# A change to a kernel

A Trainium2 kernel in raw Bass. Each change is traced through the code before it is run; then its result is given, and at the end why.

## The inputs

From the reference program:

~~~python
D_MODEL = 1024
BATCH = 1
SEQ = 256
DEPTH = 2
N_A_LAYERS = DEPTH // 2
N_B_LAYERS = DEPTH - N_A_LAYERS
PLE_DIM = 256
D_FF = 2816
EPS = 1e-6
N_SUBNORMS = 8
MLSTM_HEADS = 4
MLSTM_DV = D_MODEL // MLSTM_HEADS
MLSTM_DK = MLSTM_DV // 2
MLSTM_CHUNK = 128
MLSTM_QK_W = MLSTM_HEADS * MLSTM_DK
MLSTM_IN = 2 * MLSTM_QK_W + 2 * D_MODEL + 2 * MLSTM_HEADS
DIFF_HEAD_DIM = 64
DIFF_HEADS = D_MODEL // (2 * DIFF_HEAD_DIM)
Q_BLOCK = 128
DEPTH_2 = 1
D_CONV = D_MODEL
CONV_WIDTH = 3
N_HEADS = 16
HEAD_DIM = 64
D_ATTN = N_HEADS * HEAD_DIM
ATTN_PATTERNS = ((128, 1), (512, 4), (2048, 16))
QB = 128
IN_COLS = 4 * D_CONV + 4 * D_ATTN + 2 * D_MODEL
_drawn_inputs = setup_inputs
def setup_inputs(seed=0):
    out = dict(first_inputs(seed))
    for name, value in second_inputs(seed + 1).items():
        if name != "x":
            out[name + "_2"] = value
    return out
def setup_inputs(seed=0):
    import zlib
    import numpy as np
    out = dict(_drawn_inputs(seed))
    spreads = {}
    factors = {'norm_g_2': 8.0, 'b_merge_2': 42.401, 'final_g_2': 7.35, 'w_out_attn_2': 3.569}
    for name, (base, spread) in spreads.items():
        noise = np.random.default_rng([zlib.crc32(name.encode()), seed]).standard_normal(out[name].shape)
        drawn = base * np.exp(spread * noise) if base else spread * noise
        out[name] = jnp.asarray(drawn.astype(out[name].dtype))
    for name, factor in factors.items():
        out[name] = (out[name] * factor).astype(out[name].dtype)
    return out
~~~

## The kernel

This version passes the check below. Parts that the changes do not touch are left out, as marked.

~~~python
import math
from contextlib import ExitStack
import numpy as np
import concourse.bass as bass
from concourse import mybir
F32 = mybir.dt.float32
F32R = mybir.dt.float32r
BF16 = mybir.dt.bfloat16
I32 = mybir.dt.int32
ALU = mybir.AluOpType
ACT = mybir.ActivationFunctionType
AX = mybir.AxisListType.X
P = 128
TILES = 2
D = 1024
# ... lines 16 to 27 left out
PART = 512
# ... lines 29 to 32 left out
MH, MDK, MDV = 4, 128, 256
DH = 8
LAM0 = 0.8 - 0.6 * math.exp(-0.3)
AH, AD = 16, 64
LCOLS = 3 * P
FFN_SLOTS = 3 * NIT
_N = dict(F0=FFN_SLOTS, MI=12, MO=4, F1=FFN_SLOTS, P0=5, KV=8, F2=FFN_SLOTS, DQ=4, DO=4,
          F3=FFN_SLOTS, P1=5, HI=40, HC=4, HA=4, HO=4)
S = {}
_at = 0
for _k, _v in _N.items():
    S[_k] = _at
    _at += _v
TOTAL = _at
T = {k: i for i, k in enumerate(("F0", "MI", "MO", "F1", "P0", "KV", "F2", "DQ", "DO", "F3", "P1",
                                 "HI", "HC", "HA", "HO"))}
PRE = dict(F0=0, MI=1, F1=2, P0=3, KV=4, F2=4, DQ=5, F3=6, P1=7, HI=8)
# ... lines 50 to 52 left out
GAIN = dict(F0=0, MI=16, F1=32, P0=48, F2=64, DQ=80, F3=96, P1=112, KV=128, HI=136)
CONVW = 144
T_FACTOR = dict(MO=ZS, DO=ZS * (1.0 - LAM0))
H_ORDER = [8, 9, 10, 11, 12, 13, 0, 4, 1, 5, 6, 2, 7, 3, 14, 15, 16, 17, 18, 19]
H_UNIT_NO = {0: 0, 1: 2, 2: 4, 3: 6, 7: 8, 9: 10, 11: 12, 13: 14}
H_PLACE = {0: 0, 1: 1, 2: 0, 3: 1, 6: 0, 7: 0, 8: 1, 9: 1, 10: 0, 11: 0, 12: 1, 13: 1, 14: 0, 15: 1}
H_S_FREE = {2: 1, 3: 3, 6: 5, 8: 7, 10: 9, 12: 11, 14: 13, 15: 15}
H_CONVOLVE = {(9, 0): 0, (9, 1): 1, (10, 0): 2, (10, 1): 3, (11, 0): 4, (12, 0): 5, (12, 1): 6, (13, 0): 7}
# ... lines 61 to 66 stand in the diff
    if j == 2 * PRE["DQ"] and not t:
        return 2 * j - 1
    return 2 * j + t
# ... lines 70 to 84 left out
def program(nc, A, out):
    ctx = ExitStack()
    with ctx:
        def sb(name, shape, dt=F32):
            return ctx.enter_context(nc.sbuf_tensor(name, shape, dt))
        def sem(name):
            return ctx.enter_context(nc.semaphore(name))
        w_raw = sb("w_raw", [P, NRAW, SLOT])
        w_hi = sb("w_hi", [P, NSPL, SLOT], F32R)
# ... lines 94 to 103 stand in the diff
        squares = sb("squares", [P, D], BF16)
        ident = sb("ident", [P, P])
        causal = sb("causal", [P, LCOLS])
        upto = sb("upto", [P, P])
        ones = sb("ones", [P, P])
        last_row = sb("last_row", [P, P])
        gcol = sb("gcol", [P, 168])
        ssq = sb("ssq", [P, 40])
        meansq = sb("meansq", [P, 40])
        zed = sb("zed", [P, 40])
        nt_ = sb("nt_", [P, 16])
        rstd = sb("rstd", [P, 20])
        f_ssq = sb("f_ssq", [P, 4])
        f_stat = sb("f_stat", [P, 8])
        wg_raw = sb("wg_raw", [P, KT, 8])
        wg_hi = sb("wg_hi", [P, KT, 8], F32R)
        wg_lo = sb("wg_lo", [P, KT, 8], F32R)
        rel = sb("rel", [P, LCOLS])
        times = sb("times", [P, LCOLS])
        ARENA = 13856
        arena = sb("arena", [P, ARENA])
        def area(at, *shape):
            n = int(np.prod(shape))
            assert at + n <= ARENA, (at, shape)
            v = arena[:, at:at + n]
            if len(shape) == 2:
                v = v.rearrange("p (a b) -> p a b", a=shape[0])
            if len(shape) == 3:
                v = v.rearrange("p (a b c) -> p a b c", a=shape[0], b=shape[1])
            return v
# ... lines 134 to 172 left out
        h_v = area(0, TILES, D)
        h_kT = area(2048, 8, 256)
        h_qT = area(4096, 8, 256)
        h_o = area(4096, 8, TILES, P)
        h_s = area(6144, 2, TILES, 512)
# ... lines 178 to 187 stand in the diff
        h_m = area(6144, TILES, D)
        f_gain = area(8192, D)
# ... lines 190 to 194 left out
        iota_i = arena[:, 8448:8448 + LCOLS].bitcast(I32)
        iand_i = arena[:, 8832:8832 + 2 * LCOLS].bitcast(I32)
        build = area(9600, 4, LCOLS)
        bg_bc = sb("bg_bc", [P, 8])
        warm_rows = arena[:, 11776:12032].bitcast(BF16)
        acc = ctx.enter_context(nc.psum_tensor("acc", [P, TILES, D], F32))
        gu = ctx.enter_context(nc.psum_tensor("gu", [P, TILES, 512], F32))
        tb = ctx.enter_context(nc.psum_tensor("tb", [P, 2, 512], F32))
# ... lines 203 to 220 left out
        dve_link = sem("dve_link")
# ... lines 222 to 226 left out
        ht_lo_ready = sem("ht_lo_ready")
# ... lines 228 to 259 left out
        def tok(t):
            return slice(t * P, (t + 1) * P)
# ... lines 262 to 284 left out
        def h_rows(n):
            return (hT_hi, hT_lo) if n % 2 else (hE_hi, hE_lo)
# ... lines 287 to 339 left out
        h_pl_ready = sem("h_pl_ready")
        h_scores = sem("h_scores")
# ... lines 342 to 349 stand in the diff
        h_conv = sem("h_conv")
        h_z_ready = sem("h_z_ready")
# ... lines 352 to 359 left out
        def _(sp):
            def small_loads():
                sp.dma_start(rows2[0:8], A["kv_norm"].rearrange("(k c) -> k c", c=P)).then_inc(rows2_landed, 16)
                sp.dma_start(rows2[8:16], A["norm_g_2"][0].rearrange("(k c) -> k c", c=P)
                             ).then_inc(rows2_landed, 16)
                sp.dma_start(rows2[16:40], A["conv_w_2"][0].rearrange("w (k c) -> (w k) c", c=P)
                             ).then_inc(rows2_landed, 16)
                sp.dma_start(p_nat, A["p"][0, 0].rearrange("(t p) c -> p t c", p=P)).then_inc(p_landed, 16)
                sp.dma_start(bg_bc[:], A["mlstm_b_gates"].broadcast_to([P, 8])).then_inc(wg_landed, 16)
                sp.dma_start(wg_raw[:], A["mlstm_w_in"][0].rearrange("(k p) c -> p k c", p=P)[:, :, 3072:3080]
                             ).then_inc(wg_landed, 16)
            def load(slot, halves):
                if slot.turn is None and slot.s == 1:
                    sp.wait_ge(x_landed[0], 16)
                    sp.dma_start(x[:, 1, :], A["x"][0, tok(1), :]).then_inc(x_landed[1], 16)
                if slot.turn is None and slot.s == 2:
                    sp.wait_ge(raw_landed[0], 32)
                if slot.turn is None and slot.s == NRAW:
                    small_loads()
                if slot.turn is None and slot.s == NRAW + 1:
                    sp.dma_start(gain_bc, A["norm_g"][0, 1].rearrange("(o d) -> o d", o=1).broadcast_to([P, D])
                                 ).then_inc(gain_landed, 16)
                if slot.turn is not None or slot.s >= NRAW:
                    sp.wait_ge(lo_ready, slot.count(-NRAW))
                for view, src in halves:
                    sp.dma_start(view, src).then_inc(raw_landed[slot.raw], 16)
            def ffn(name, w_in, w_out):
# ... lines 387 to 401 left out
                with sp.Fori(0, (NIT - 3) // 2) as i:
# ... lines 403 to 407 left out
                a = At(s0 + FFN_SLOTS - 4)
                up(NIT - 1, a, 0)
# ... lines 410 to 416 stand in the diff
                    order = [(c, j) for j in range(2) for c in cols]
                for i, (col, j) in enumerate(order):
                    slot = At(s0 + i)
# ... lines 420 to 425 stand in the diff
                src = w_proj.rearrange("(f p) c -> p f c", p=P)
                load(slot, [(dst[:, f, :], src[:, f, :]) for f in range(2)])
                linear(S[name] + 1, w_gate, (0, 512))
            both = (0, 512)
            ffn("F0", A["w_ffn_in"][0, 0], A["w_ffn_out"][0, 0])
            linear(S["MI"], A["mlstm_w_in"][0], [512 * c for c in range(6)])
            linear(S["MO"], A["mlstm_w_out"][0], both)
            ffn("F1", A["w_ffn_in"][0, 1], A["w_ffn_out"][0, 1])
            ple("P0", A["w_ple_proj"][0], A["w_ple_gate"][0])
            linear(S["KV"], A["w_kv"], [512 * c for c in range(4)])
            ffn("F2", A["w_ffn_in"][1, 0], A["w_ffn_out"][1, 0])
            linear(S["DQ"], A["diff_w_q"][0], both)
# ... lines 438 to 444 stand in the diff
            for t in range(TILES):
                sp.wait_ge(out_ready, t + 1)
                sp.dma_start(out[0, tok(t), 0:512], f_out[:, t, 0:512]).then_inc(out_landed, 16)
                sp.wait_ge(out_half_ready, t + 1)
                sp.dma_start(out[0, tok(t), 512:1024], f_out[:, t, 512:1024]).then_inc(out_landed, 16)
            sp.wait_ge(out_landed, 32 * TILES)
        @block.gpsimd
        def _(pool):
            pool.iota(iota_i[:, 0:P], pattern=[[-1, P]], base=256, channel_multiplier=1).then_inc(iota_ready, 1)
            pool.iota(iota_i[:, P:LCOLS], pattern=[[-1, 2 * P]], base=256 + P,
                      channel_multiplier=1).then_inc(iota_ready, 1)
            pool.memset(ident[:], 0.0).then_inc(ident_ready, 1)
            pool.wait_ge(ident_ready, 1)
            pool.affine_select(out=ident[:], in_=ident[:], compare_op=ALU.not_equal, fill=1.0, base=0,
# ... lines 459 to 466 left out
            pool.affine_select(out=causal[:, P:LCOLS], in_=causal[:, P:LCOLS], compare_op=ALU.is_ge, fill=FAR,
# ... lines 468 to 472 left out
            def subtract(slot):
                pool.wait_ge(hi_ready, slot.count())
                for part in range(SLOT // PART):
                    cols = slice(PART * part, PART * part + PART)
                    ins = pool.tensor_tensor(w_lo[:, slot.spl, cols], w_raw[:, slot.raw, cols],
                                             w_hi[:, slot.spl, cols].bitcast(F32), ALU.subtract)
                ins.then_inc(lo_ready, 1)
            pool.wait_ge(lo_ready, 1)
            subtract(At(1))
            pool.wait_ge(lo_ready, 3)
            for s in range(3, NSPL):
                subtract(At(s))
            pool.wait_ge(wg_split, 1)
            pool.tensor_tensor(wg_lo[:], wg_raw[:], wg_hi[:].bitcast(F32), ALU.subtract).then_inc(wg_split, 1)
            with pool.Fori(0, TOTAL // NSPL - 1) as i:
                for j in range(NSPL):
                    subtract(At(NSPL + j, i))
            for s in range(TOTAL - TOTAL % NSPL, TOTAL):
                subtract(At(s))
        @block.scalar
        def _(act):
# ... lines 494 to 498 left out
            def round_hi(slot):
# ... lines 500 to 502 left out
                nc.scalar.copy(w_hi[:, slot.spl, :], w_raw[:, slot.raw, :]).then_inc(hi_ready, 1)
# ... lines 504 to 506 left out
            def load_gain(row):
                act.dma_start(gain_bc, row.rearrange("(o d) -> o d", o=1).broadcast_to([P, D])
# ... lines 509 to 521 left out
            def t_hi(q, t, halves=(0, 1)):
                for half in halves:
# ... lines 524 to 526 left out
                    if q in GAIN:
                        act.wait_ge(t_scaled, scaled_units(u))
                        nc.scalar.copy(hi, b).then_inc(t_hi_ready, 1)
# ... lines 530 to 535 left out
                    else:
                        nc.scalar.copy(hi, b).then_inc(t_hi_ready, 1)
            def boundary(following, post_sum, between=lambda: None, late=lambda: None):
# ... lines 539 to 549 left out
                if following in ("KV", "HI"):
# ... lines 551 to 562 left out
            def ffn(name, following):
# ... lines 564 to 567 left out
                def iteration(n, a, has_down):
# ... lines 569 to 585 left out
                    if n < NIT - 1:
                        silu(1)
                        if n == 0 and name == "F0":
                            ahead(a)
                            ahead(b)
                            act.wait_ge(wg_landed, 32)
                            nc.scalar.copy(wg_hi[:], wg_raw[:]).then_inc(wg_split, 1)
# ... lines 593 to 599 stand in the diff
                        return
                    def hidden_hi(t):
                        act.wait_ge(ht_in_psum, turned_count(f, n, t))
                        nc.scalar.copy((hT_hi, xT_hi)[t][:, 0:2, tok(t)],
# ... lines 604 to 612 left out
                def skewed_two():
                    def silu(n, t):
# ... lines 615 to 618 left out
                            act.wait_ge(rstd_ready, 2 * m + t + 1)
                        nc.scalar.activation(sg[:, n, :], gu[:, n, 0:CH], ACT.Silu,
# ... lines 621 to 627 stand in the diff
                    ahead(At(s0 + 1))
                    silu(1, 0)
# ... lines 630 to 643 left out
                def by_rows(n, i, a):
# ... lines 645 to 651 left out
                    for j in range(2):
                        act.wait_ge(h_ready, i * 4 + (2 * NIT * f + 2 * n + j + 1))
                        nc.scalar.copy(h_rows(n)[0][:, j, :], up_rows(j)[:, 0:2 * P]).then_inc(row_hi_ready, 1)
# ... lines 655 to 658 left out
            def p_hi(layer):
                act.wait_ge(pt_in_psum, layer + 1)
                nc.scalar.copy(pT_hi[:], (acc[:, 1, 0:512], tb[:, 1, :])[layer].rearrange("p (k c) -> p k c", k=2)
# ... lines 662 to 687 left out
            def mlstm():
# ... lines 689 to 722 left out
                nc.scalar.copy(m_C.rearrange("p (a b) -> p a b", a=2), gu[:]).then_inc(m_state_ready, 1)
# ... lines 724 to 727 left out
                def turned_p(t):
                    act.wait_ge(m_pt_in_psum, t + 1)
                    nc.scalar.copy(m_PT[t], tb[:, t, :]).then_inc(m_pt_ready, 1)
# ... lines 731 to 756 left out
            def diff():
                m, s0 = PRE["DQ"], S["DQ"]
                def evacuate(t, half):
                    act.wait_ge(rstd_ready, 2 * m + t + 1)
                    act.wait_ge((tile0_used, slot_used)[t], s0 + 2 * half + 2)
                    cols = slice(512 * half, 512 * half + 512)
# ... lines 763 to 781 left out
                def turned(i):
# ... lines 783 to 785 left out
                    nc.scalar.copy(difT[:, i % 2, :], tb[:, 1, 0:256]).then_inc(d_dt_ready, 1)
# ... lines 787 to 798 left out
                load_gain(A["norm_g"][1, 3])
# ... lines 800 to 846 left out
            def hybrid():
                m, s0 = PRE["HI"], S["HI"]
                def r(t):
                    return rstd[:, 2 * m + t:2 * m + t + 1]
                def step(k):
                    h = k
                    if h < AH:
                        act.wait_ge(h_negmax, h + 1)
                        at = 0
                        for t in range(TILES):
                            e = h_sc[:, h % 2, at:at + P * (t + 1)]
# ... lines 858 to 869 stand in the diff
                        w = H_UNIT_NO[c] + t
                        act.wait_ge(h_pl_in_psum, w + 1)
                        nc.scalar.copy(dst[:, :, tok(t)], tb[:, 1, :].rearrange("p (k c) -> p k c", k=4)
                                       ).then_inc(h_pl_ready, 1)
                steps = 0
                for c in range(20):
                    for j in range(2):
                        if 2 * c + j >= 2 and c < 18:
# ... lines 878 to 884 stand in the diff
                        act.wait_ge(rstd_ready, 2 * m + 2)
                        for t in range(TILES):
# ... lines 887 to 890 left out
                    if c == 15:
                        act.wait_ge(h_conv, 8)
                        act.dma_start(h_bm, A["b_merge_2"].broadcast_to([P, 2 * D])).then_inc(h_bm_landed, 16)
# ... lines 894 to 901 left out
                for t in range(TILES):
                    act.wait_ge((tile0_used, slot_used)[t], S["HC"])
                    act.wait_ge(h_z_ready, 4)
                    for half in range(2):
                        nc.scalar.copy(xT_hi[:, 4 * half:4 * half + 4, tok(t)],
# ... lines 907 to 912 left out
                act.dma_start(f_gain, A["final_g_2"].rearrange("(o d) -> o d", o=1).broadcast_to([P, D])
# ... lines 914 to 926 left out
                for t in range(TILES):
                    for half in range(2):
                        cols = slice(512 * half, 512 * half + 512)
                        act.wait_ge(x_ready, x_count(8, t, half))
                        nc.scalar.activation(squares[:, cols], x[:, t, cols], ACT.Square,
# ... lines 932 to 937 left out
            def first_hi(part):
                act.wait_ge(raw_landed[0], At(0).raw_count())
                cols = slice(512 * part, 512 * part + 512)
                nc.scalar.copy(w_hi[:, 0, cols], w_raw[:, 0, cols]
                               ).then_inc(first_hi_part if part < 3 else hi_ready, 1)
            act.dma_start(x[:, 0, :], A["x"][0, tok(0), :]).then_inc(x_landed[0], 16)
            act.dma_start(rows1, A["norm_g"].rearrange("l n (k c) -> (l n k) c", c=P)).then_inc(rows1_landed, 16)
# ... lines 945 to 971 left out
            act.dma_start(p_nat, A["p"][1, 0].rearrange("(t p) c -> p t c", p=P)).then_inc(p_landed, 16)
            act.dma_start(lamv, A["diff_lambda"][0].rearrange("(o a) d -> o (a d)", o=1).broadcast_to([P, 256])
                          ).then_inc(d_landed, 16)
            act.dma_start(subln, A["diff_subln"].rearrange("o d -> d o")).then_inc(d_landed, 16)
# ... lines 976 to 999 left out
        def _(dve):
# ... lines 1001 to 1006 left out
            def rsqrt_steps(sums, mean, z, tmp, inv_n, root=None):
                link(v.tensor_scalar(mean, sums, inv_n, EPS, ALU.mult, ALU.add))
                link(v.tensor_scalar(z.bitcast(I32), mean.bitcast(I32), -0.5, MAGIC, ALU.mult, ALU.add))
                for c in (3.0, 12.0, 768.0):
# ... lines 1011 to 1013 left out
                    else:
                        link(v.tensor_tensor(tmp, z, mean, ALU.mult))
                        link(v.tensor_tensor(tmp, tmp, z, ALU.mult))
                        to = z if root is None or c < 768.0 else root
# ... lines 1018 to 1025 left out
            def t_units(q, t, halves=(0, 1), amid=None):
# ... lines 1027 to 1031 left out
                def low(u):
                    half = u % 2
                    dve.wait_ge(t_hi_ready, u + 1)
                    to = (slice(4 * half, 4 * half + 4), tok(t))
# ... lines 1036 to 1041 left out
                    else:
                        v.tensor_tensor(xT_lo[:, to[0], to[1]], b, hi, ALU.subtract).then_inc(t_lo_ready, 1)
# ... lines 1044 to 1057 left out
            def boundary(name, gain_no, weight, last_slot, following, before=None, between=None):
                n = POST[name]
                dve.wait_ge(gain_landed, 16 * gain_no)
                for t in range(TILES):
# ... lines 1062 to 1067 left out
                    for half in range(2):
                        cols = slice(512 * half, 512 * half + 512)
# ... lines 1070 to 1073 left out
                        y = acc[:, t, cols]
                        link(v.scalar_tensor_tensor(y, y, zed[:, i:i + 1], gain_bc[:, cols], ALU.mult, ALU.mult))
                        v.scalar_tensor_tensor(x[:, t, cols], y, weight * ZS, x[:, t, cols],
# ... lines 1077 to 1082 left out
                    elif t and following in ("KV", "HI"):
# ... lines 1084 to 1092 left out
            def ffn(name, gain_no, following):
# ... lines 1094 to 1097 left out
                def by_rows(n, i):
# ... lines 1099 to 1117 left out
                    for j in range(2):
                        dve.wait_ge(row_hi_ready, i * 4 + row_count(f, n, 2, j))
                        ins = v.tensor_tensor(lo[:, j, :], up_rows(j)[:, 0:2 * P], hi[:, j, :].bitcast(F32), ALU.subtract)
                    ins.then_inc(ht_lo_ready, 1)
                def iteration(n):
# ... lines 1123 to 1139 left out
                        hidden(0)
                    if n < NIT - 1:
# ... lines 1142 to 1149 stand in the diff
                        v.tensor_tensor((hT_lo, xT_lo)[t][:, 0:2, tok(t)],
                                        tb[:, t, 0:2 * P].rearrange("p (k c) -> p k c", k=2),
                                        (hT_hi, xT_hi)[t][:, 0:2, tok(t)].bitcast(F32), ALU.subtract
                                        ).then_inc(ht_lo_ready, 1)
# ... lines 1154 to 1156 left out
                def skewed_two():
                    def hidden(n, t):
                        dve.wait_ge(silu_ready, 2 * NIT * f + 2 * t + n + 1)
                        v.scalar_tensor_tensor((hs, hs_next)[n][:, t, :], gu[:, n, CH:2 * CH],
                                               rstd[:, 2 * m + t:2 * m + t + 1], sg[:, n, :], ALU.mult, ALU.mult
# ... lines 1162 to 1169 stand in the diff
                    t_units(name, 1, amid=first_hidden)
                    hidden(1, 0)
# ... lines 1172 to 1189 left out
            def p_lo(layer):
                dve.wait_ge(pt_hi_ready, layer + 1)
                v.tensor_tensor(pT_lo[:], (acc[:, 1, 0:512], tb[:, 1, :])[layer].rearrange("p (k c) -> p k c", k=2),
                                pT_hi[:].bitcast(F32), ALU.subtract).then_inc(pt_lo_ready, 1)
# ... lines 1194 to 1199 left out
            def mlstm():
# ... lines 1201 to 1225 left out
                v.scalar_tensor_tensor(m_lf.rearrange("p (t h) -> p t h", t=2), f, 0.0,
                                       m_l.rearrange("p (t h) -> p t h", t=2), ALU.min, ALU.subtract
# ... lines 1228 to 1230 left out
                link(v.tensor_tensor(m_a.rearrange("p (t h) -> p t h", t=2), li,
                                     m_b.rearrange("p (t h) -> p t h", t=2), ALU.subtract))
                def diag(t):
                    v.tensor_tensor(m_diag.rearrange("p (h c) -> p h c", h=MH),
                                    ident[:].unsqueeze(1).broadcast_to([P, MH, P]),
                                    m_a[:, 4 * t:4 * t + 4].unsqueeze(2).broadcast_to([P, MH, P]),
# ... lines 1237 to 1258 left out
                v.tensor_tensor(m_exp0[:, 4:8], m_a[:, 0:4], m_lrow[:, 4:8], ALU.subtract).then_inc(m_exps, 1)
# ... lines 1260 to 1263 left out
                v.tensor_tensor(m_exp1[:, 4:8], m_prev, m_mx[:, 4:8], ALU.subtract).then_inc(m_exps, 1)
# ... lines 1265 to 1294 left out
                v.reciprocal(m_rden, m_den).then_inc(m_rden_ready, 1)
# ... lines 1296 to 1302 left out
                def gate_gain(c, t):
                    dve.wait_ge(m_o_gate, 2 * (c - 4) + t + 1)
                    cols = slice(512 * (c - 4), 512 * (c - 4) + 512)
# ... lines 1306 to 1311 left out
                for t in range(TILES):
# ... lines 1313 to 1320 left out
                    for h in range(MH):
                        cols = slice(MDV * h, MDV * h + MDV)
# ... lines 1323 to 1331 left out
            def diff():
# ... lines 1333 to 1371 left out
                def normed(t, half):
                    c = 32 + 8 * t + 4 * half
                    cols = slice(512 * half, 512 * half + 512)
                    v.tensor_tensor(qn[:, t, cols].rearrange("p (h c) -> p h c", h=4),
                                    acc[:, t, cols].rearrange("p (h c) -> p h c", h=4),
                                    hstat[:, c:c + 4].unsqueeze(2).broadcast_to([P, 4, P]), ALU.mult
                                    ).then_inc(d_y_ready, 1)
                def lam():
                    dve.wait_ge(d_lamexp, 1)
                    link(v.tensor_scalar(lamp[:, 5:6], lamp[:, 3:4], lamp[:, 2:3], -LAM0, ALU.subtract, ALU.add))
# ... lines 1382 to 1423 left out
            def hybrid():
                m, s0 = PRE["HI"], S["HI"]
# ... lines 1426 to 1430 left out
                def step(k):
                    h = k
# ... lines 1433 to 1439 stand in the diff
                        v.tensor_reduce(st[:, 2:3], s[:, 0:P], AX, ALU.min)
                        v.tensor_reduce(st[:, 3:4], s[:, P:LCOLS], AX, ALU.min).then_inc(h_negmax, 1)
                    h = k - 1
                    if 0 <= h < AH:
                        dve.wait_ge(h_exped, h + 1)
                        s = h_sc[:, h % 2, :]
                        v.tensor_tensor_reduce(s[:, 0:P], s[:, 0:P], times[:, 0:P], 1.0, 0.0, ALU.mult, ALU.add,
# ... lines 1447 to 1460 stand in the diff
                        dve.wait_ge((tile0_used, slot_used)[t], s0 + 2 * c + 2)
                        if c in H_S_FREE:
                            dve.wait_ge(h_pl_in_psum, H_S_FREE[c] + t)
                        s = h_s[:, H_PLACE[c], t, :] if c in H_PLACE else None
                        if c < 2:
                            ins = v.tensor_scalar(s, bank(c, t), r(t), float(AD) ** -0.5, ALU.mult, ALU.mult)
                        elif c < 4 or c in (6, 8):
                            ins = v.tensor_scalar(s, bank(c, t), r(t), None, ALU.mult)
                        elif c < 6:
                            ins = v.tensor_scalar(h_v[:, t, 512 * (c - 4):512 * (c - 4) + 512], bank(c, t), r(t),
# ... lines 1471 to 1499 left out
                steps = 0
                for c in range(18):
# ... lines 1502 to 1508 stand in the diff
                            convolve(H_CONVOLVE[c, j])
# ... lines 1510 to 1516 stand in the diff
                            v.tensor_tensor(o, o, h_s[:, H_PLACE[c], t, :].rearrange("p (k c) -> p k c", k=4),
                                            ALU.mult).then_inc(h_gated, 1)
# ... lines 1519 to 1521 left out
                for t in range(TILES):
                    gate_before_sigmoid(18, t)
                    gate_before_sigmoid(19, t)
                    for half in range(2):
                        dve.wait_ge(t_hi_ready, 4 * T["HC"] + 2 * t + half + 1)
                        at = (slice(4 * half, 4 * half + 4), tok(t))
                        v.tensor_tensor(xT_lo[:, at[0], at[1]], h_zT[:, at[0], at[1]],
                                        xT_hi[:, at[0], at[1]].bitcast(F32), ALU.subtract).then_inc(t_lo_ready, 1)
                dve.wait_ge(h_sig, 4)
                for t in range(TILES):
                    dve.wait_ge((tile0_used, slot_used)[t], S["HC"] + 4)
                    for half, src in enumerate((gu, tb)):
                        cols = slice(512 * half, 512 * half + 512)
                        ins = v.tensor_tensor(h_m[:, t, cols], src[:, t, :], h_gc[:, t, cols], ALU.mult)
# ... lines 1536 to 1544 left out
                for t in range(TILES):
                    z, tmp, mean, part = (f_stat[:, 4 * t + i:4 * t + i + 1] for i in range(4))
                    for half, src in enumerate((gu, tb)):
                        cols = slice(512 * half, 512 * half + 512)
                        dve.wait_ge((tile0_used, slot_used)[t], S["HO"] + 2 * half + 2)
                        v.tensor_tensor(x[:, t, cols], src[:, t, :], x[:, t, cols], ALU.add
                                        ).then_inc(x_ready, 1)
                        dve.wait_ge(x_ready, x_count(8, t, half))
                        v.scalar_tensor_tensor(f_out[:, t, cols], x[:, t, cols], ZS, f_gain[:, cols],
# ... lines 1554 to 1560 left out
                    for c in (3.0, 12.0, 768.0):
                        link(v.tensor_scalar(tmp, z, mean, z, ALU.mult, ALU.mult))
                        ins = v.tensor_scalar(z, tmp, c, z, ALU.subtract, ALU.mult)
# ... lines 1564 to 1569 left out
            def build_tables():
                dve.wait_ge(iota_ready, 2)
                fdist, m4, m16 = (build[:, i, :] for i in range(3))
                v.tensor_scalar(iand_i[:, 0:LCOLS], iota_i, 3, None, ALU.bitwise_and)
                v.tensor_scalar(iand_i[:, LCOLS:2 * LCOLS], iota_i, 15, None, ALU.bitwise_and)
                link(v.tensor_scalar(fdist, iota_i, -256.0, None, ALU.add))
                v.tensor_scalar(m4, iand_i[:, 0:LCOLS], 0.0, None, ALU.is_equal)
                link(v.tensor_scalar(m16, iand_i[:, LCOLS:2 * LCOLS], 0.0, None, ALU.is_equal))
# ... lines 1578 to 1581 left out
                link(v.tensor_tensor(rel[:], m4, fdist, ALU.subtract))
# ... lines 1583 to 1587 left out
            def first_lo():
                for part in range(4):
                    cols = slice(512 * part, 512 * part + 512)
# ... lines 1591 to 1641 left out
        def _(pe):
            mm = nc.tensor.matmul
# ... lines 1644 to 1739 left out
            def ffn(name, following):
                f, s0 = FFN_NO[name], S[name]
                def gate_up_rows(n, i, a):
                    for half in range(2):
                        slot = a.plus(half)
                        pe.wait_ge(lo_ready, slot.count())
                        for part, pair_of in enumerate((gate_rows, up_rows)):
                            if half == 0 and part == 0:
                                pe.wait_ge(h_ready, i * 4 + (2 * NIT * f + 2 * n))
                            if half == 0 and part == 1:
                                pe.wait_ge(ht_lo_ready, i * 2 + ht_count(f, n - 1))
# ... lines 1751 to 1767 left out
                def down_n(n, turn, slot):
                    pe.wait_ge(ht_lo_ready, ht_count(f, n) if turn is None else turn * 2 + ht_count(f, n))
# ... lines 1770 to 1845 left out
                pe.wait_ge(ht_lo_ready, ht_count(f, n - 1))
# ... lines 1847 to 1849 left out
                pe.wait_ge(ht_lo_ready, ht_count(f, n, 0))
# ... lines 1851 to 1854 left out
                down_tile(a.plus(3), xT_hi, xT_lo, 1, False, True, amid=lambda: t_of_x(following, 0, (0,)),
                          low=lambda: pe.wait_ge(ht_lo_ready, ht_count(f, n, 1)))
# ... lines 1857 to 1881 left out
            def mlstm():
# ... lines 1883 to 1904 left out
                def cumulate():
                    pe.wait_ge(m_logf, 1)
                    mm(tb[:, 1, 16:24], upto[:], m_lf, start=True, stop=True).then_inc(m_cum, 1)
                chunk(2, {0: turn_gates, 3: cumulate})
                def spread(t):
# ... lines 1910 to 1912 left out
                    mm(tb[:, 0, :], ones[:], m_diag, start=True, stop=True).then_inc(m_spread, 1)
                chunk(3, {0: lambda: spread(0)})
                pe.wait_ge(m_last_rhs, 1)
                mm(tb[:, 1, 24:32], last_row[:], m_last, start=True, stop=True).then_inc(m_last_in_psum, 1)
# ... lines 1917 to 2129 left out
            def hybrid():
                s0 = S["HI"]
                def step(k):
                    h = k
                    if h < AH and h % 2 == 0:
                        if h == 0:
# ... lines 2136 to 2170 stand in the diff
                    w = H_UNIT_NO[c] + t
                    if 0 < w <= 12:
# ... lines 2173 to 2175 left out
                    for k in range(4):
                        ins = nc.tensor.transpose(tb[:, 1, tok(k)], h_s[:, H_PLACE[c], t, tok(k)], ident[:])
                    ins.then_inc(h_pl_in_psum, 1)
                by_tile(s0, 4, "HI", acc_outs, (lambda: t_of_x("HI", 1, (0,)), None), lambda: t_of_x("HI", 1, (1,)))
                steps = 0
                for c in range(2, 18):
# ... lines 2182 to 2185 left out
                    for j in range(2):
                        for t in range(TILES):
# ... lines 2188 to 2194 stand in the diff
                    for i in range(4):
                        if i == 0:
# ... lines 2197 to 2209 left out
                pe.wait_ge(h_o_ready, AH)
# ... lines 2211 to 2214 left out
            def turn_gains(part):
                if part == 1:
                    pe.wait_ge(rows1_landed, 16)
                    nc.tensor.transpose(acc[:, 0, 0:P], rows1, ident[:]).then_inc(gcol_in_psum, 1)
                else:
                    pe.wait_ge(rows2_landed, 16 * 3)
                    nc.tensor.transpose(acc[:, 0, 512:552], rows2[0:40], ident[0:40, 0:40]
                                        ).then_inc(gcol_in_psum, 1)
            def keep_warm(count):
                for _ in range(count):
                    mm(gu[:, 1, :], warm_rows[:, 0:P], warm_rows, start=True, stop=True)
# ... lines 2226 to 2236 left out
            def turn_keys(t):
                pe.wait_ge(kv_copied, 4)
                for w in (2 * t, 2 * t + 1):
                    if t:
                        pe.wait_ge(kt_ready, w - 1)
                    for k in range(4):
                        ins = nc.tensor.transpose(acc[:, w % 2, tok(k)], kn[:, t, tok(4 * (w % 2) + k)], ident[:])
# ... lines 2244 to 2282 left out
~~~

## The check

Each version is built for the chip and then run in the instruction-level simulator with its race detector on. The run must end, and the outputs must be finite and agree with the reference within bounds. A version can fail by a data race, a semaphore race, a deadlock, NaN or inf, wrong values, a read of memory that it has not written, or a refusal by the build. The simulator fills memory that was never written with NaN and refuses most reads of bytes that still belong to an earlier tile.

## Change 1, to the kernel above

~~~diff
--- before.py
+++ after.py
@@ -61,6 +61,8 @@
 H_UNITS_AT = {(2, 0): 0, (2, 1): 1, (3, 0): 2, (4, 0): 3, (8, 1): 7, (10, 1): 9, (12, 1): 11, (14, 1): 13}
 H_EVAC = {**{c: 2 * c + 2 for c in range(10)}, 11: 22, 13: 24}
 H_SILU = {10: 2, 12: 4, 14: 6, 15: 8}
+H_TURN_SLOT = 19
+H_STEPS = 16 + 5
 def sum_no(j, t):
     if j == 2 * POST["F2"] + 1 and t:
         return 2 * j + 2
@@ -94,10 +96,8 @@
         w_lo = sb("w_lo", [P, NSPL, SLOT], F32R)
         xT = sb("xT", [P, KT, 2, TILES * P], F32R)
         xT_hi, xT_lo = xT[:, :, 0, :], xT[:, :, 1, :]
-        hT_hi = sb("hT_hi", [P, 2, TILES * P], F32R)
-        hT_lo = sb("hT_lo", [P, 2, TILES * P], F32R)
-        hE_hi = sb("hE_hi", [P, 2, TILES * P], F32R)
-        hE_lo = sb("hE_lo", [P, 2, TILES * P], F32R)
+        hidden_T = sb("hidden_T", [P, 4, 2, TILES * P], F32R)
+        hT_hi, hT_lo, hE_hi, hE_lo = (hidden_T[:, i] for i in range(4))
         pT_hi = sb("pT_hi", [P, 2, TILES * P], F32R)
         pT_lo = sb("pT_lo", [P, 2, TILES * P], F32R)
         x = sb("x_res", [P, TILES, D])
@@ -178,10 +178,14 @@
         h_uT = area(8192, 8, 256)
         h_zT = area(10240, 8, 256)
         h_sc = area(12288, 2, LCOLS)
-        h_pT = area(13056, 2, LCOLS)
+        h_pb = area(13056, 4, 2 * 3 * 32)
+        h_pT = hidden_T[:].rearrange("p f k c -> p (f k c)").bitcast(F32)[:, 0:4 * LCOLS].rearrange(
+            "p (w i n) -> p w i n", w=2, i=6)
+        h_bounce = [nc.dram_tensor(f"h_bounce{w}", (4, P, 2 * LCOLS // 4), F32, kind="Internal").ap()
+                    for w in range(2)]
         h_mx = area(13824, 2, 4)
         h_den = area(13832, 4, 2)
-        h_rden = area(13840, 4, 2)
+        h_rden = area(13840, 8, 2)
         h_gc = area(0, TILES, D)
         h_ga = area(2048, TILES, D)
         h_bm = area(8192, 2 * D)
@@ -342,8 +346,9 @@
         h_negmax = sem("h_negmax")
         h_exped = sem("h_exped")
         h_p_ready = sem("h_p_ready")
-        h_pt_in_psum = sem("h_pt_in_psum")
-        h_pt_ready = sem("h_pt_ready")
+        h_blocks_turned = sem("h_blocks_turned")
+        h_bounced = sem("h_bounced")
+        h_pt_landed = sem("h_pt_landed")
         h_pv_in_psum = sem("h_pv_in_psum")
         h_o_ready = sem("h_o_ready")
         h_silu = sem("h_silu")
@@ -410,7 +415,20 @@
                 up(NIT - 1, a.plus(1), 1)
                 down(NIT - 2, a.plus(2))
                 down(NIT - 1, a.plus(3))
-            def linear(s0, w, cols, halves_first=False):
+            def turn_heads(m):
+                sp.wait_ge(h_blocks_turned, 2 * m + 2)
+                if m:
+                    sp.wait_ge(h_pt_landed, 64 * m)
+                for i in range(4):
+                    sp.dma_start(h_bounce[m % 2][i].rearrange("(j b) n -> b j n", j=4), h_pb[32 * i:32 * i + 32]
+                                 ).then_inc(h_bounced, 16)
+                if m >= 2:
+                    sp.wait_ge(h_pv_in_psum, 2 * m - 2)
+                sp.wait_ge(h_bounced, 64 * (m + 1))
+                for i in range(4):
+                    sp.dma_start(h_pT[:, m % 2, :, 32 * i:32 * i + 32],
+                                 h_bounce[m % 2][i].rearrange("c (n a) -> c n a", a=32)).then_inc(h_pt_landed, 16)
+            def linear(s0, w, cols, halves_first=False, after={}):
                 src = w.rearrange("(k p) c -> p k c", p=P)
                 order = [(c, j) for c in cols for j in range(2)]
                 if halves_first:
@@ -420,6 +438,8 @@
                     dst = w_raw[:, slot.raw, :].rearrange("p (k c) -> p k c", k=4)
                     load(slot, [(dst[:, 2 * k:2 * k + 2, :],
                                  src[:, 4 * j + 2 * k:4 * j + 2 * k + 2, col:col + 512]) for k in range(2)])
+                    if i in after:
+                        turn_heads(after[i])
             def ple(name, w_proj, w_gate):
                 slot = At(S[name])
                 dst = w_raw[:, slot.raw, :].rearrange("p (f c) -> p f c", f=2)
@@ -438,7 +458,8 @@
             linear(S["DO"], A["diff_w_out"][0], both, halves_first=True)
             ffn("F3", A["w_ffn_in"][1, 1], A["w_ffn_out"][1, 1])
             ple("P1", A["w_ple_proj"][1], A["w_ple_gate"][1])
-            linear(S["HI"], A["w_in_2"][0], [512 * c for c in H_ORDER])
+            linear(S["HI"], A["w_in_2"][0], [512 * c for c in H_ORDER],
+                   after={H_TURN_SLOT + 2 * m: m for m in range(AH // 2)})
             linear(S["HC"], A["w_out_conv_2"][0], both)
             linear(S["HA"], A["w_out_attn_2"][0], both)
             linear(S["HO"], A["w_o_2"][0], both)
@@ -593,7 +614,7 @@
                         if has_down and name != "F0":
                             ahead(a.plus(2))
                         act.wait_ge(ht_in_psum, turned_count(f, n))
-                        nc.scalar.copy(hT_hi[:], tb[:, 0, :].rearrange("p (k c) -> p k c", k=2)
+                        nc.scalar.copy(hT_hi, tb[:, 0, :].rearrange("p (k c) -> p k c", k=2)
                                        ).then_inc(ht_hi_ready, 1)
                         if has_down and name == "F0":
                             ahead(a.plus(2))
@@ -621,7 +642,7 @@
                                              scale=rstd[:, 2 * m + t:2 * m + t + 1]).then_inc(silu_ready, 1)
                     def turned(n):
                         act.wait_ge(ht_in_psum, turned_count(f, n))
-                        nc.scalar.copy(hT_hi[:], tb[:, 0, :].rearrange("p (k c) -> p k c", k=2)
+                        nc.scalar.copy(hT_hi, tb[:, 0, :].rearrange("p (k c) -> p k c", k=2)
                                        ).then_inc(ht_hi_ready, 1)
                     silu(0, 0)
                     t_hi(name, 1)
@@ -858,12 +879,6 @@
                             ins = nc.scalar.activation(e, e, ACT.Exp, scale=-1.0, bias=h_mx[:, h % 2, 2 + t:3 + t])
                             at += P * (t + 1)
                         ins.then_inc(h_exped, 1)
-                    h = k - 2
-                    if 0 <= h < AH:
-                        act.wait_ge(h_pt_in_psum, h + 1)
-                        if h >= 2:
-                            act.wait_ge(h_pv_in_psum, h - 1)
-                        nc.scalar.copy(h_pT[:, h % 2, :], tb[:, 0, 0:LCOLS]).then_inc(h_pt_ready, 1)
                 def units(c):
                     dst = H_UNITS[c]
                     for t in range(TILES):
@@ -878,7 +893,7 @@
                             ahead(At(s0 + 2 * c + j))
                         if H_UNITS.get(H_UNITS_AT.get((c, j))) is not None:
                             units(H_UNITS_AT[c, j])
-                        if c >= 5 and steps < AH + 3:
+                        if c >= 5 and steps < H_STEPS:
                             step(steps)
                             steps += 1
                     if c in (10, 12, 14, 15):
@@ -1142,8 +1157,8 @@
                         if n:
                             take_row()
                         dve.wait_ge(ht_hi_ready, turned_count(f, n))
-                        v.tensor_tensor(hT_lo[:], tb[:, 0, :].rearrange("p (k c) -> p k c", k=2),
-                                        hT_hi[:].bitcast(F32), ALU.subtract).then_inc(ht_lo_ready, 1)
+                        v.tensor_tensor(hT_lo, tb[:, 0, :].rearrange("p (k c) -> p k c", k=2),
+                                        hT_hi.bitcast(F32), ALU.subtract).then_inc(ht_lo_ready, 1)
                         return
                     def hidden_lo(t):
                         dve.wait_ge(ht_hi_ready, turned_count(f, n, t))
@@ -1162,8 +1177,8 @@
                                                ).then_inc(h_ready, 1)
                     def low(n):
                         dve.wait_ge(ht_hi_ready, turned_count(f, n))
-                        v.tensor_tensor(hT_lo[:], tb[:, 0, :].rearrange("p (k c) -> p k c", k=2),
-                                        hT_hi[:].bitcast(F32), ALU.subtract).then_inc(ht_lo_ready, 1)
+                        v.tensor_tensor(hT_lo, tb[:, 0, :].rearrange("p (k c) -> p k c", k=2),
+                                        hT_hi.bitcast(F32), ALU.subtract).then_inc(ht_lo_ready, 1)
                     def first_hidden():
                         dve.wait_ge(rstd_ready, 2 * m + 1)
                         hidden(0, 0)
@@ -1433,7 +1448,7 @@
                     if h < AH:
                         dve.wait_ge(h_scores, h + 1)
                         if h >= 2:
-                            dve.wait_ge(h_pt_in_psum, h - 1)
+                            dve.wait_ge(h_blocks_turned, h - 1)
                         s, st = h_sc[:, h % 2, :], h_mx[:, h % 2, :]
                         link(v.scalar_tensor_tensor(s, rel[:], -(2.0 ** (-8.0 * (h + 1) / AH)),
                                                     gu[:, h % 2, 0:LCOLS], ALU.mult, ALU.subtract))
@@ -1447,14 +1462,18 @@
                                                h_den[:, h % 4, 0:1])
                         link(v.tensor_tensor_reduce(s[:, P:LCOLS], s[:, P:LCOLS], times[:, P:LCOLS], 1.0, 0.0,
                                                     ALU.mult, ALU.add, h_den[:, h % 4, 1:2]))
-                        v.reciprocal(h_rden[:, h % 4, :], h_den[:, h % 4, :]).then_inc(h_p_ready, 1)
-                    h = k - 3
+                        v.reciprocal(h_rden[:, h % 8, :], h_den[:, h % 4, :]).then_inc(h_p_ready, 1)
+                        if h >= 2 and h % 2 == 0:
+                            dve.wait_ge(h_bounced, 64 * (h // 2))
+                        to = h_pb[:, :, 96 * (h % 2):96 * (h % 2) + 96].rearrange("p j (n a) -> p n j a", n=3)
+                        v.transpose(to, s.rearrange("p (n j b) -> p n j b", n=3, j=4)).then_inc(h_blocks_turned, 1)
+                    h = k - 5
                     if 0 <= h < AH:
                         dve.wait_ge(h_pv_in_psum, h + 1)
                         at = AD * (h % 2)
                         v.tensor_tensor(h_o[:, h // 2, :, at:at + AD],
                                         gu[:, h % 2, LCOLS:512].rearrange("p (t c) -> p t c", t=2),
-                                        h_rden[:, h % 4, :].unsqueeze(2).broadcast_to([P, TILES, AD]), ALU.mult
+                                        h_rden[:, h % 8, :].unsqueeze(2).broadcast_to([P, TILES, AD]), ALU.mult
                                         ).then_inc(h_o_ready, 1)
                 def take(c):
                     for t in range(TILES):
@@ -1502,7 +1521,7 @@
                     for j in range(2):
                         if H_UNITS_AT.get((c, j)) in (11, 13):
                             z_units(c - 1)
-                        if c >= 5 and steps < AH + 3:
+                        if c >= 5 and steps < H_STEPS:
                             step(steps)
                             steps += 1
                         if (c, j) in H_CONVOLVE:
@@ -1510,7 +1529,7 @@
                     if c < 10 or c in (11, 13):
                         take(c)
                     elif c in (14, 15):
-                        dve.wait_ge(h_o_ready, AH)
+                        dve.wait_ge(h_o_ready, 8 * (c - 13))
                         for t in range(TILES):
                             dve.wait_ge(h_silu, H_SILU[c] - 1 + t)
                             o = h_o[:, 4 * (c - 14):4 * (c - 14) + 4, t, :]
@@ -2136,35 +2155,28 @@
                             pe.wait_ge(h_pl_ready, 8)
                         if h >= 2:
                             pe.wait_ge(h_negmax, h)
-                        if h >= 4:
-                            pe.wait_ge(h_o_ready, h - 3)
+                        if h >= 6:
+                            pe.wait_ge(h_o_ready, h - 5)
                         for t in range(TILES):
                             for a in range(2):
                                 b = slice(AD * a, AD * a + AD)
                                 ins = mm(gu[:, a, P * t:P * t + P * (t + 1)], h_qT[b, h // 2, tok(t)],
                                          h_kT[b, h // 2, 0:P * (t + 1)], start=True, stop=True)
                         ins.then_inc(h_scores, 2)
-                    h = k - 2
+                    h = k - 5
                     if 0 <= h < AH:
-                        pe.wait_ge(h_p_ready, h + 1)
-                        if h >= 1:
-                            pe.wait_ge(h_pt_ready, h)
-                        for i in range(3):
-                            ins = nc.tensor.transpose(tb[:, 0, tok(i)], h_sc[:, h % 2, tok(i)], ident[:])
-                        ins.then_inc(h_pt_in_psum, 1)
-                    h = k - 3
-                    if 0 <= h < AH:
-                        pe.wait_ge(h_pt_ready, h + 1)
-                        if h + 2 < AH:
-                            pe.wait_ge(h_negmax, h + 3)
-                        if h >= AH - 2:
+                        pe.wait_ge(h_pt_landed, 64 * (h // 2 + 1))
+                        if h + 4 < AH:
+                            pe.wait_ge(h_negmax, h + 5)
+                        if h >= 2:
                             pe.wait_ge(h_o_ready, h - 1)
                         o = gu[:, h % 2, LCOLS:512]
-                        pt = h_pT[:, h % 2, :]
                         vc = slice(AD * h, AD * h + AD)
-                        mm(o[:, 0:AD], pt[:, 0:P], h_v[:, 0, vc], start=True, stop=True)
-                        mm(o[:, AD:2 * AD], pt[:, P:2 * P], h_v[:, 0, vc], start=True, stop=False)
-                        mm(o[:, AD:2 * AD], pt[:, 2 * P:3 * P], h_v[:, 1, vc], start=False, stop=True
+                        def keys(n):
+                            return h_pT[:, (h // 2) % 2, 3 * (h % 2) + n, :]
+                        mm(o[:, 0:AD], keys(0), h_v[:, 0, vc], start=True, stop=True)
+                        mm(o[:, AD:2 * AD], keys(1), h_v[:, 0, vc], start=True, stop=False)
+                        mm(o[:, AD:2 * AD], keys(2), h_v[:, 1, vc], start=False, stop=True
                            ).then_inc(h_pv_in_psum, 1)
                 def unit(c, t):
                     pe.wait_ge(h_evac, H_EVAC[c])
@@ -2188,7 +2200,7 @@
                             across_tile(At(s0 + 2 * c + j), j, t, acc_outs(c % 2, t))
                             if (c, j) in H_UNITS_AT:
                                 unit(H_UNITS_AT[c, j], t)
-                        if c >= 5 and steps < AH + 3:
+                        if c >= 5 and steps < H_STEPS:
                             step(steps)
                             steps += 1
                 for t in range(TILES):
~~~

### Trace

**Step 1. Hunks, in order.**
- Constants: `H_TURN_SLOT = 19`, `H_STEPS = 21` (was `AH + 3` = 19).
- `hidden_T` [P, 4, 2, 256] replaces the four hT/hE tensors, which become views.
- `h_pb` = area(13056, 4, 192) stands where `h_pT` stood; `h_pT` is an F32 view of `hidden_T`; `h_bounce0/1` are new DRAM tensors; `h_rden` grows to 8 entries.
- Semaphores `h_blocks_turned`, `h_bounced`, `h_pt_landed` replace `h_pt_in_psum` and `h_pt_ready`.
- SP: `turn_heads(m)` follows HI load 19 + 2m, for m = 0..7.
- ACT: `hT_hi[:]` becomes `hT_hi`; the PSUM copy to `h_pT` is removed.
- DVE: 32×32 `transpose` into `h_pb`; output scaling moves from k−3 to k−5; the gate wait becomes `8 * (c - 13)`.
- PE: identity transposes into tb bank 0 removed; PV at k−5; waits changed.

**Step 2. Space and shapes.** `h_pb` has 4·192 = 768 floats, 13056 to 13824, where `h_mx` starts. `h_den` is 13832..13840 and `h_rden` 13840..13856, exactly `ARENA`. `hidden_T` holds 2048 floats per partition, as the four tensors did; `h_pT` takes 4·384 = 1536 and splits as 2·6·128. The views have shape [P, 2, 256], so `h_rows(n)[0][:, j, :]` still fits.

**Step 3. Is the transpose layout right?** The input `"p (n j b) -> p n j b"` is read in 32-column blocks. The Trainium skill says the VectorE transpose yields independently transposed 32×32 blocks.
- For partition block i, h_pb[32i+b, j, 96·hh + 32n + a] = s[32i+a, 128n + 32j + b].
- `"(j b) n -> b j n"` puts that at bounce[i][32j+b, 96·hh + 32n + a].
- The load `"c (n a) -> c n a"` has six blocks numbered 3·hh + n and writes columns 32i..32i+31.
- Thus h_pT[key c, w, 3·hh + n, query] = s[query, 128n + c].

`keys(n)` takes index `3 * (h % 2) + n`, the same three blocks as the old `pt` slices. Both SBUF DMA sides keep partitions in dim 0 (32 rows out, 128 in). Operands are F32 in SBUF with one input; no page forbids the three-dimensional free pattern. The remaining doubt is whether the builder takes it for `transpose`, which no printed line decides.

**Step 4. Same-engine read after write.** The second `tensor_tensor_reduce` goes through `link`, so `s` is complete before `v.transpose` reads it; the first reduce is earlier in a strict FIFO. `h_rden` is written before the transpose, whose increment leads through SP, DMA and PE to `h_pv_in_psum`, awaited before the scaling reads it. Head h writes entry h % 8 at step h+1 and it is read at h+5; its overwrite is at h+9. Four entries would have collided; eight do not.

**Step 5. `h_pb` and `h_sc` reuse.** Head 2 (DVE step 3) waits `h_bounced` ≥ 64, all four stores of pair 0; head 14 waits 448, pairs 0..6. Odd heads follow in order. Rewriting `h_sc` for head h waits `h_blocks_turned` ≥ h−1; step h−1 turned head h−2, so the count is already issued and cannot block forever.

**Step 6. Can DMA counts mix?** Every issue adds 16, four per pair. SP waits 64·(m+1) on `h_bounced` before loading, and 64·m on `h_pt_landed` before the next stores. No later pair's increments are in flight under an earlier threshold, the hazard the Trainium skill describes for two DMAs sharing a semaphore. For m = 2, bounce 0 is rewritten after 128 landed, hence after pair 0 was read. `h_pT` slot 0 waits `h_pv_in_psum` ≥ 2, heads 0 and 1; for m = 7 it waits 12, through head 11, pair 5. Those are exact.

**Step 7. `hidden_T` and FFN F3.** SP loads after two heads are turned; scores come from PE after F3, so old reads are behind them. The FFN's F32R reads are not repeated later.

**Step 8. gu banks.** Could PV hit a bank that DVE reads? PV of h sits at step h+5.
- Step 5, head 0, bank 0: `h_negmax` ≥ 5 covers head 4; head 6 is not scored yet.
- Step 6, head 1, bank 1: scores for 6 and 7 have just been issued. The wait covers head 5. DVE reads head 7 at step 7, after step 6 has waited for `h_pv_in_psum` ≥ 2, this PV.
- Head 13, step 18: no negmax wait, since 17 ≥ 16. `h_o_ready` ≥ 12 means head 11 was scaled at DVE step 16, after head 15's scores were read at step 15.

The previous output in the bank is covered by `h_o_ready` ≥ h−1. Scores at even h wait `h_o_ready` ≥ h−5, and PE has issued PV only through h−6, so all outputs are read. The three PV matmuls are adjacent, so no score matmul's start splits the accumulating pair.

**Step 9. Does SP blocking deadlock?** Step k belongs to slot 10 + k. Turn m needs DVE step 2m+2, hence PE through slot 12+2m and ACT step 2m+1; slots through 19+2m have been requested. Its `h_pv_in_psum` ≥ 2m−2 is met at PE step 2m+2. In the other direction, without turn m DVE stops in step 2m+3, ACT (for m up to 5) in step 2m+4 after rounding for slot 14+2m, PE in step 2m+5 after slot 15+2m. Load 19+2m needs the split of slot 19+2m−NRAW. `NRAW`, `NSPL` and `ahead` are left out; a lookahead above eight slots would close a cycle, and the arena leaves little SBUF for one. For m = 0: load 19, PE needed through slot 12. For m = 7: load 33, PE needed through slot 26. The formula stays the same.

**Step 10. The tail.** Twenty-one steps occupy slots 10..30, ending at c = 15, j = 0. At c = 14 DVE has run step 19 and needs `h_o_ready` ≥ 8 for h_o rows 0..3, heads 0..7. At c = 15 step 20 has supplied 16. The old wait of 16 at c = 14 would have hung, since head 15 is scaled in step 20; the new count avoids this. `h_gc` overlays `h_v`; its writer is left out, but DVE's gating follows the c = 15 wait, by which every PV is done.

**Step 11. Removed waits.** PE's `h_p_ready` wait goes with the transposes; the increments merely remain unread. ACT's `h_pv_in_psum` wait guarded the old `h_pT`; SP now has it. tb bank 0 loses a user; units up to w = 12 keep tb bank 1 under `h_pl_ready`. `h_o` overlays `h_qT`, but head h is scaled after PV, well after its pair's scores.

**Step 12. Weighing.** No fault was found. The riskiest access is the reload of `h_pT` over the slot of pair m−2, closed by `sp.wait_ge(h_pv_in_psum, 2 * m - 2)`; the reuse of `h_pb` is closed by `dve.wait_ge(h_bounced, 64 * (h // 2))`. What remains is builder acceptance of the transpose pattern and the unseen lookahead. The forecast is a pass.

Verdict before the run: it passes the check (chance of passing: 80 in 100).

### Result

The version passed the check. It also gave the right result on a Trainium2 chip.

## Why change 1 passed

A near version failed with a data race:

~~~text
PsumBankConflict: PSUM bank conflict (core 0): PE WRITE(gu) and the earlier DVE READ(gu) both use PSUM bank 4, partitions 0-31, and nothing orders them: the earlier instruction is DVE instruction #1343 and engine PE is only synchronized with DVE instructions through #1334.
[cut]
~~~

From that version to this one:

~~~diff
--- before.py
+++ after.py
@@ -1530,5 +1530,5 @@
                         take(c)
                     elif c in (14, 15):
-                        dve.wait_ge(h_o_ready, AH)
+                        dve.wait_ge(h_o_ready, 8 * (c - 13))
                         for t in range(TILES):
                             dve.wait_ge(h_silu, H_SILU[c] - 1 + t)
@@ -2167,4 +2167,6 @@
                     if 0 <= h < AH:
                         pe.wait_ge(h_pt_landed, 64 * (h // 2 + 1))
+                        if h + 4 < AH:
+                            pe.wait_ge(h_negmax, h + 5)
                         if h >= 2:
                             pe.wait_ge(h_o_ready, h - 1)
~~~

The easiest place to break is the PV output, which shares a bank of `gu` with the scores. Scores of head h fill columns 0 to 383 of `gu[:, h % 2, :]`, and PV of head h fills columns 384 to 511.

PV now runs at k − 5, so at PE step 5 head 0 writes `gu[:, 0, :]`. DVE may still be reading head 4's scores there, in its step 4. `h_pt_landed` ≥ 64 proves that heads 0 and 1 were turned, not that head 4's scores were read. PE's last `h_negmax` wait, at the scores of head 4, reached 4, so it covered heads 0 to 3. `pe.wait_ge(h_negmax, h + 5)` supplies the missing order: value 5 comes after DVE's read of head 4.

The near version lacks this wait. Its message names a PE write and a DVE read in bank 4. `acc` fills four banks, so bank 4 is likely `gu[:, 0, :]` and the head even; the message does not name the heads. Odd heads 1 to 9 are ordered by the score wait of the same step: at step 6 it is already 6. Head 11 runs at step 16, which has no scores; the last score wait reached 14, so head 11 too needs the new wait, which is 16 and covers head 15. From head 12 on there is no head h + 4, and `h_o_ready` ≥ h − 1 covers the older reads.

The deciding rule, from the Trainium skill's PSUM page and the message, is that two engines on one bank and quadrant need an order even at disjoint columns. The kernel before the change had `pe.wait_ge(h_negmax, h + 3)` for PV at k − 3.

The trace in hindsight. The forecast was right, and step 8 decided it: "`h_negmax` ≥ 5 covers head 4" is the line whose absence the near version's run exposes. It also recounts head 1 and head 13 correctly. One count in step 9 is false: "PE in step 2m+5 after slot 15+2m". DVE stops in step 2m+3 before it scales head 2m−2, so for m = 1 to 5 PE already stops in step 2m+4, after slot 14+2m, at `pe.wait_ge(h_o_ready, h - 5)`. For m = 7 there is no head 16, so the stop that step 9 gives for DVE does not apply either; DVE and PE run until step 19. These slips did not change the forecast. Step 12 names the reload of `h_pT` as the riskiest access; its wait, 2m − 2, recounts exactly, but the near run broke at the bank of step 8 instead.

Step 9 rested on `NRAW`, `NSPL` and `ahead`, which are left out, and on a guess about free SBUF. Step 3 left open whether the builder takes the transpose pattern. The pass settles both for this build, and the separate chip run shows the right result there.

To carry over. When a pipeline stage that writes a PSUM bank is moved to a later step, recount which newer item of the same bank parity another engine is reading at that step, and check that the writer's wait reaches that item's count, even if the columns are disjoint.
